# A change to a kernel

A Trainium2 kernel in raw Bass. Each change is traced through the code before it is run; then its result is given, and at the end why.

## The inputs

From the reference program:

~~~python
D_MODEL = 1024
BATCH = 1
SEQ = 128
DEPTH = 2
DEC_BATCH = 1
DEC_SEQ = 128
PAST_LEN = 128
GRID_W = 64
N_EVEN = (DEPTH + 1) // 2
N_ODD = DEPTH // 2
EPS = 1e-6
SSD_HEADS = 16
SSD_HEAD_DIM = 64
D_SSD = SSD_HEADS * SSD_HEAD_DIM
SSD_GROUPS = 2
SSD_STATE = 128
SSD_CONV = 5
SSD_CHUNK = 128
CONV_DIM = D_SSD + 2 * SSD_GROUPS * SSD_STATE
ATT_HEADS = 16
ATT_KV_HEADS = 4
ATT_REP = ATT_HEADS // ATT_KV_HEADS
ATT_HEAD_DIM = 64
D_ATT = ATT_HEADS * ATT_HEAD_DIM
ATT_KV_DIM = ATT_KV_HEADS * ATT_HEAD_DIM
WINDOW = 128
ATT_BLOCK = 128
ATT_SCALE = ATT_HEAD_DIM ** -0.5
ROPE_BASE = 10000.0
GLA_HEADS = 4
GLA_DK = D_MODEL // 2
GLA_DV = D_MODEL
GLA_HEAD_K = GLA_DK // GLA_HEADS
GLA_HEAD_V = GLA_DV // GLA_HEADS
GLA_LOWRANK = 16
GLA_GATE_NORM = 16.0
GLA_CHUNK = 64
N_EXPERT_GROUPS = 4
EXPERTS_PER_GROUP = 4
N_EXPERTS = N_EXPERT_GROUPS * EXPERTS_PER_GROUP
TOP_K = 2
D_EXPERT = 512
D_IN_EVEN = D_SSD + CONV_DIM + 2 * SSD_HEADS + D_ATT + 2 * ATT_KV_DIM
~~~

The reference program's inputs, by name, type and shape:

~~~text
x_prompt: float32 [1, 128, 1024]
x_sample: float32 [1, 128, 1024]
cache_k_attn: float32 [1, 1, 128, 4, 64]
cache_v_attn: float32 [1, 1, 128, 4, 64]
state_ssd_fwd: float32 [1, 1, 16, 64, 128]
state_ssd_bwd: float32 [1, 1, 16, 64, 128]
state_gla_fwd: float32 [1, 1, 4, 128, 256]
state_gla_bwd: float32 [1, 1, 4, 128, 256]
c: float32 [1, 1024]
c_ctx: float32 [1024]
w_ada: float32 [2, 1024, 6144]
b_ada: float32 [2, 6144]
norm_mix_w: float32 [2, 1024]
norm_ffn_w: float32 [2, 1024]
w_in_even: float32 [1, 1024, 4128]
conv_w: float32 [1, 5, 1536]
conv_b: float32 [1, 1536]
dt_bias_fwd: float32 [1, 16]
dt_bias_bwd: float32 [1, 16]
a_log_fwd: float32 [1, 16]
a_log_bwd: float32 [1, 16]
d_skip: float32 [1, 16]
ssd_norm_w: float32 [1, 1024]
attn_sink: float32 [1, 16]
w_out_even: float32 [1, 2048, 1024]
w_in_odd: float32 [1, 1024, 3104]
w_gk2_fwd: float32 [1, 16, 512]
b_gk_fwd: float32 [1, 512]
w_gk2_bwd: float32 [1, 16, 512]
b_gk_bwd: float32 [1, 512]
gla_norm_w: float32 [1, 256]
w_out_odd: float32 [1, 1024, 1024]
w_router_group: float32 [2, 1024, 4]
b_router_group: float32 [2, 4]
w_router_expert: float32 [2, 1024, 16]
b_router_expert: float32 [2, 16]
w_gate_exp: float32 [2, 16, 1024, 512]
w_up_exp: float32 [2, 16, 1024, 512]
w_down_exp: float32 [2, 16, 512, 1024]
final_norm_w: float32 [1024]
~~~

## The kernel

This version passes the check below. Parts that the changes do not touch are left out, as marked.

~~~python
from contextlib import ExitStack
import numpy as np
import concourse.bass as bass
from concourse import mybir
F32 = mybir.dt.float32
ACT = mybir.ActivationFunctionType
ALU = mybir.AluOpType
AX = mybir.AxisListType
P = 128
D = 1024
KT = D // P
T = 256
NS = 2
GRID_W = 64
# ... lines 15 to 23 left out
NE, FE = 16, 512
FT = FE // P
CHUNK = 2048
RING = 6
PER_EXPERT = 6
PAIRS = NE // 2
DEEP = 2 * PER_EXPERT
CAP = 64
PAIR_ORDER = [(a, c) for c in range(PER_EXPERT) for a in range(2)]
assert DEEP == 2 * RING and RING >= PER_EXPERT
# ... lines 34 to 39 left out
def constants():
# ... lines 41 to 46 left out
    c[MEAN_D] = 1.0 / D
    c[MEAN_V] = 1.0 / GV
    c[LE], c[GE], c[GT], c[LT] = k <= m, k >= m, k > m, k < m
    for n, cond in ((BLE, k <= m), (BGE, k >= m), (BGT, k > m), (BLT, k < m)):
        c[n] = (cond & same) / 16.0
    c[IOTA], c[IOTA + 1] = m - FAR, m + P - FAR
    quarter = 16
    inv = (np.float32(10000.0) ** (-np.arange(quarter, dtype=np.float32) / np.float32(quarter))).astype(np.float32)
    d = i % 64
    pos = np.where(d[:, None] < 32, m // GRID_W, m % GRID_W).astype(np.float32)
    ang = (pos * inv[d % quarter][:, None]).astype(np.float32)
    c[COS], c[SIN] = np.cos(ang), np.sin(ang)
    for q in range(P):
        if q % 32 < quarter:
            c[ROT][q + quarter, q] = -1.0
        else:
            c[ROT][q - quarter, q] = 1.0
    return np.ascontiguousarray(c.transpose(1, 0, 2))
DTX, DTA, DTT, DTE, DTU, DTL, DT, TE, WS = 0, 64, 128, 192, 256, 320, 384, 448, 480
CBM = 512
GSS, GRM = 400, 408
MX, NEGM, RSUM, SNKD, SNKE, RINV = 0, 16, 32, 48, 64, 80
(LG, GMAX, OHG, GEX, EPR, EL, EMX, OH1, P2, M2, OH2, DEN, GPR, LOC, EX, RMS, RTOK, CMB, VAL, VMX, SEL, RK, CNT, LBR) = \
    (0, 40, 48, 56, 64, 96, 104, 120, 128, 136, 144, 152, 156, 160, 168, 176, 180, 192, 224, 232, 256, 288, 320, 328)
HUGE = 1e30
def build(nc, A, O):
    with ExitStack() as ctx:
        def sb(name, shape):
            return ctx.enter_context(nc.sbuf_tensor(name, shape, F32))
        sems = {}
        def S(name):
            if name not in sems:
                sems[name] = ctx.enter_context(nc.semaphore(name))
            return sems[name]
        ring = sb("ring", [P, RING, CHUNK])
        cst = sb("cst", [P, NCONST, P])
        xT = sb("xT", [P, KT, T])
        hT = sb("hT", [P, KT, T])
        rows = sb("rows", [P, 2, P])
        feat = sb("feat", [P, 2 * P])
        csilu = sb("csilu", [P, KT, 32])
        mods = sb("mods", [P, 2, 48, NS])
        rstd = sb("rstd", [P, GH, T])
        conv = sb("conv", [P, CONV_TILES * (NS * (P + TAPS - 1) + T)])
        zs = sb("zs", [P, KT, T])
        yatt = sb("yatt", [P, KT, T])
        qT = sb("qT", [P, KT, T])
        kv = sb("kv", [P, NS, 512])
        xtok = sb("xtok", [P, NS, D])
        btok = sb("btok", [P, 2 * P])
        wide = sb("wide", [P, 6, 2048])
        wdt = sb("wdt", [P, KT, 32])
        wlr = sb("wlr", [P, KT, 32])
        wr = sb("wr", [P, 2, KT, 32])
        fold = sb("fold", [P, 32])
        br = sb("br", [P, 2, 20])
        dtb = sb("dtb", [P, 32])
        alog = sb("alog", [P, 32])
        dskb = sb("dskb", [P, HEADS])
        dsk = sb("dsk", [P, KT])
        sink = sb("sink", [P, HEADS])
        ckv = sb("ckv", [P, 2, 256])
        wg = sb("wg", [LOWRANK + 1, 2, 512])
        lr = sb("lr", [LOWRANK + 1, 2 * T])
        tiny = sb("tiny", [P, 1024])
        mean_row = sb("mean_row", [P, 32])
        need = ctx.enter_context(nc.sbuf_tensor("need", [P, 2], mybir.dt.int32))
        pref = sb("pref", [P, 4])
        eps = sb("eps", [P, 1])
        ps = ctx.enter_context(nc.psum_tensor("ps", [P, 8, 512], F32))
        zero = rows[:, :, :].rearrange("p a b -> p (a b)")
        def C(n):
            return cst[:, n, :]
        def W(i):
            return wide[:, i, :]
        xpf = conv[:, 0:CONV_TILES * NS * (P + TAPS - 1)]
        xpad = xpf.rearrange("p (a b c) -> p a b c", a=CONV_TILES, b=NS)
        hTf = hT[:, :, :].rearrange("p k t -> p (k t)")
        xbf = conv[:, CONV_TILES * NS * (P + TAPS - 1):]
        xbc = xbf.rearrange("p (k t) -> p k t", k=CONV_TILES)
# ... lines 127 to 133 stand in the diff
        ATT = xpf[:, 0:1024].rearrange("p (s h t) -> p s h t", s=NS, h=GH)
        ATB = xpf[:, 1024:2048].rearrange("p (s h t) -> p s h t", s=NS, h=GH)
        CT = W(0).rearrange("p (i t) -> p i t", i=PAIRS)
        DISP, DISW = W(2), W(3)
# ... lines 138 to 144 stand in the diff
        OUT_BANK = ((1, 2, 5, 6), (5, 6, 1, 2))
        STAT_BANK = {1: 0, 2: 0, 3: 0, 4: 4}
        TOK_BANK = (1, 2, 0, 3)
        TOK_ORDER = (0, 2, 1, 3)
        CT_BANK = (4, 5, 6, 4)
        O_HG = W(4)[:, 1024:1536].rearrange("p (k c) -> p k c", k=KT)
        O_ACT, O_SIL = W(5)[0:CAP, 512:1024], W(5)[0:CAP, 1024:1536]
        O_HT = W(4)[:, 1536:1792].rearrange("p (f c) -> p f c", f=FT)
        O_CT = W(5)[0:CAP, 1536:1792]
        O_DISP, O_DISW = W(5)[:, 1792:1920], W(5)[:, 1920:2048]
        O_YS = W(1)[0:CAP, 0:1024]
        def tk(s):
            return slice(s * P, (s + 1) * P)
        def heads(ap, n=HEADS):
            return ap.rearrange("p (h w) -> p h w", h=n)
        w_in = (A["w_in_even"][0], A["w_in_odd"][0])
        w_out = (A["w_out_even"][0], A["w_out_odd"][0])
        IN = ([1024 + 256 * i for i in range(6)] + [3616, 3872] + [256 * i for i in range(4)]
              + [2592 + 256 * i for i in range(4)],
              [256 * i for i in range(12)])
# ... lines 165 to 173 stand in the diff
                     ("a", 19), ("w", 15), ("a", 20), ("a", 21), ("a", 22), ("a", 23), ("o", 0), ("a", 24), ("a", 25),
                     ("a", 26), ("o", 1), ("a", 27), ("o", 2), ("a", 28), ("o", 3), ("a", 29), ("a", 30), ("a", 31)]
                  + [("o", c) for c in range(4, 8)] + [("a", i) for i in range(32, 40)]
                  + [("moe0", NE * PER_EXPERT), ("in1", len(IN[1])), ("out1", n_out), ("moe1", NE * PER_EXPERT)])
        for name, n in groups:
# ... lines 179 to 185 stand in the diff
                turn_of.append(uses[h])
                before.append(lately.get(h))
                lately[h] = at + j
            at += 1 if single else n
        for j in range(RING):
            before[pos["moe0"] + j] = pos["a", 29] if j < RING - 1 else pos["o", 7]
            before[pos["moe1"] + j] = pos["out1"] + (-1 if j < 4 else 0 if j == 4 else n_out - 1)
        def in_pos(l, j):
            return pos["in1"] + j if l else pos["w", j]
        def a_pos(i):
            return pos["a", i] if i >= 0 else pos["ada"] + KT + i
        def out_pos(c):
            return pos["out1"] + c
        def slot(n, k):
            return homes[home[n]].rearrange("p (k n) -> p k n", k=k)
        def wait_landed(pe, n, rounds=0):
            pe.wait_ge(S(f"landed{home[n]}"), rounds * 16 + 16 * turn_of[n])
        def stepper(eng, name):
            count = [0]
            def step(ins):
                count[0] += 1
                ins.then_inc(S(name), 1)
                eng.wait_ge(S(name), count[0])
            return step
        def row_order(x):
            return x.rearrange("c (p j) -> c p j", j=FT)
        def rows_of(x):
            return x.rearrange("c (j p) -> c p j", j=FT)
        AUX = {}
        for name, n in (("tok", 3), ("te", 1), ("seg", 8), ("st", 4), ("tok1", 2), ("seg1", 16), ("keys", 3)):
            for j in range(n):
                AUX[name, j] = len(AUX)
        def aux_bank(name, j):
            return 3 + AUX[name, j] % 2
        def w_bank(j):
            return 1 + (j % 4 if j < 6 else j % 2)
        GROUPS = 6
        P_EXP = [9, 18, 23, 28, 33, 38]
        def y_bank(s, h):
            return ((7, 0), (3, 4))[s][h // 2]
        def turned_bank(s, a):
            return ((5, 6), (7, 0))[s][a]
        def score_bank(g):
            return 3 if g % 2 else 5
        def group(g):
            return (8, 128, 8 * g) if g < 2 else (4, 256, 4 * (g - 2))
        def place(i, n):
            return (i % 2) * (n // 2) + i // 2
        def mm(pe, out, lhsT, rhs, first, last, shared=False):
            return pe.matmul(out, lhsT, rhs, start=first, stop=last, skip_group_check=shared)
        block = ctx.enter_context(nc.Block())
        @block.sync
        def _(sp):
            def load(n, src, k):
                sp.dma_start(slot(n, k), src).then_inc(S(f"landed{home[n]}"), 16)
            def wait_free(n):
                if before[n] is not None:
                    sp.wait_ge(S("slot_used"), before[n] + 1)
            def ada(i):
                n, (l, unit), k = a_pos(i), divmod((i + KT) // KT, 3), i % KT
                wait_free(n)
                sp.dma_start(homes[home[n]], A["w_ada"][l][k * P:(k + 1) * P, unit * UNIT:(unit + 1) * UNIT]).then_inc(S(f"landed{home[n]}"), 16)
            def out_load(c):
                n = pos["o", c]
                wait_free(n)
                load(n, w_out[0][1024 * (c // 4):1024 * (c // 4) + 1024, 256 * (c % 4):256 * (c % 4) + 256].rearrange("(k p) n -> p k n", p=P), KT)
            def w_in_load(l, j):
                n = in_pos(l, j)
                wait_free(n)
                load(n, w_in[l][:, IN[l][j]:IN[l][j] + 256].rearrange("(k p) n -> p k n", p=P), KT)
            sp.dma_start(cst[:, IDENT:MEAN_D + 1, :], A["consts"][:, IDENT:MEAN_D + 1, :]).then_inc(S("ident_in"), 16)
            for s, name in enumerate(("x_prompt", "x_sample")):
                sp.dma_start(xtok[:, s, :], A[name][0]).then_inc(S("x_in"), 16)
            for i in range(-KT, 0):
                ada(i)
            def expert(l, e, c):
# ... lines 262 to 270 stand in the diff
                elif name == "a":
                    if n == 34:
                        for m in range(RING - 1):
                            first_load(0, m)
                    if n == 38:
                        first_load(0, RING - 1)
                    ada(n)
                elif name == "o":
                    out_load(n)
            for l in range(2):
                if l:
                    for j in range(len(IN[1])):
                        w_in_load(1, j)
                    for j in range(n_out):
# ... lines 285 to 298 stand in the diff
                    sp.wait_ge(S("slot_used"), base + NE * PER_EXPERT)
                    with sp.Fori(0, NE) as e:
                        with sp.Fori(1, T // CAP) as r:
                            it = e * (T // CAP - 1) + r
                            for c in range(PER_EXPERT):
                                sp.wait_ge(S(f"o{l}_used"), it * PER_EXPERT + (c + 1 - PER_EXPERT))
                                sp.dma_start(ring[:, c, :], expert(l, e, c)).then_inc(S(f"o{l}_landed"), 16)
                    sp.wait_ge(S(f"o{l}_used"), (NE * (T // CAP - 1) + 1) * PER_EXPERT)
            for a in range(2):
                for s in range(NS):
                    sp.wait_ge(S("y_high" if a else "y_low"), s + 1)
                    sp.dma_start(O[s][0][:, 512 * a:512 * a + 512], xtok[:, s, 512 * a:512 * a + 512]).then_inc(S("y_stored"), 16)
            sp.wait_ge(S("y_stored"), 64)
        SET_UP = 7
        O_STEPS = 6
        SMALL = 16 * (7 + 8 + 2 + 1 + 4)
        PARTIAL = rstd[:, 1, :]
        @block.gpsimd
        def _(pool):
            def load(dst, src):
                pool.dma_start(dst, src).then_inc(S("small_in"), 16)
            def spread(src, n):
                return src.rearrange("(a n) -> a n", a=1).broadcast_to([P, n])
            pool.memset(wr[:, :, :, :], 0.0).then_inc(S("pad_zero"), 1)
            pool.wait_ge(S("slot_used"), KT)
            pool.memset(xpf, 0.0).then_inc(S("pad_zero"), 1)
            pool.wait_ge(S("pad_zero"), 1)
            load(wdt[:, :, :], w_in[0][:, 2560:2592].rearrange("(k p) n -> p k n", p=P))
            load(dtb[:, 0:16], spread(A["dt_bias_fwd"][0], 16))
            load(dtb[:, 16:32], spread(A["dt_bias_bwd"][0], 16))
            load(alog[:, 0:16], spread(A["a_log_fwd"][0], 16))
            load(alog[:, 16:32], spread(A["a_log_bwd"][0], 16))
            load(dskb[:, :], spread(A["d_skip"][0], 16))
            load(sink[:, :], spread(A["attn_sink"][0], 16))
            for l in range(2):
                load(wr[:, l, :, 0:4], A["w_router_group"][l].rearrange("(k p) n -> p k n", p=P))
                load(wr[:, l, :, 4:20], A["w_router_expert"][l].rearrange("(k p) n -> p k n", p=P))
                load(br[:, l, 0:4], spread(A["b_router_group"][l], 4))
                load(br[:, l, 4:20], spread(A["b_router_expert"][l], 16))
            load(ckv[:, 0, :], A["cache_k_attn"][0, 0].rearrange("t h d -> t (h d)"))
            load(ckv[:, 1, :], A["cache_v_attn"][0, 0].rearrange("t h d -> t (h d)"))
            load(wlr[:, :, :], w_in[1][:, 3072:3104].rearrange("(k p) n -> p k n", p=P))
            load(wg[0:16, 0, :], A["w_gk2_fwd"][0])
            load(wg[0:16, 1, :], A["w_gk2_bwd"][0])
            load(wg[16:17, 0, :], A["b_gk_fwd"])
            load(wg[16:17, 1, :], A["b_gk_bwd"])
            pool.wait_ge(S("dtA"), 1)
            pool.wait_ge(S("conv_done"), CONV_TILES)
            pool.wait_ge(S("consts_in"), 16)
            for n, (name, last) in enumerate((("", 0), ("seg", 3), ("seg", 7), ("seg1", 7))):
                if n:
                    pool.wait_ge(S("aux_raw"), AUX[name, last] + 1)
                a0 = DTA + 16 * n
                pool.tensor_tensor(heads(U), C(GE if n % 2 else LE)[:, None, :].broadcast_to([P, HEADS, P]),
                                   tiny[:, a0:a0 + 16][:, :, None].broadcast_to([P, HEADS, P]),
                                   ALU.mult).then_inc(S("U_ready"), 1)
            pool.wait_ge(S("proj_free"), 8)
            pool.wait_ge(S("small_in"), SMALL)
            pool.wait_ge(S("ssd_stored"), 32)
            for n, keys in enumerate((kv[:, 0, 0:256], kv[:, 1, 0:256], ckv[:, 0, :])):
                pool.tensor_copy(W(5)[:, n * 512:(n + 1) * 512].rearrange("p (j a d) -> p j a d", j=KVH, a=2),
                                 keys.rearrange("p (j d) -> p j d", j=KVH)[:, :, None, :].broadcast_to([P, KVH, 2, 64])).then_inc(S("keys_twice"), 1)
            for l in range(2):
                if l:
                    pool.wait_ge(S("gy_turned"), 4)
                    pool.wait_ge(S("mods"), 6)
                else:
                    pool.wait_ge(S("yss"), 1)
                    pool.wait_ge(S("aux_out"), len(AUX))
                    pool.wait_ge(S("mods"), 3)
                pool.tensor_copy(XG[:, :, T:T + NS], mods[:, l, 24:24 + KT, :]).then_inc(S("xg_shift"), 1)
                for k in range(KT):
                    pool.wait_ge(S("x_ready"), (2 * l + 1) * KT + k + 1)
                    pool.tensor_tensor(XG[:, k, 0:T].rearrange("p (s t) -> p s t", s=NS), xT[:, k, :].rearrange("p (s t) -> p s t", s=NS),
                                       mods[:, l, 32 + k, :][:, :, None].broadcast_to([P, NS, P]), ALU.mult).then_inc(S("xg"), 1)
                for a in range(2):
                    pool.wait_ge(S("h_mult"), 2 * l + a + 1)
                    pool.tensor_tensor(hT[:, 4 * a:4 * a + 4, tk(1)], hT[:, 4 * a:4 * a + 4, tk(1)],
                                       mods[:, l, 24 + 4 * a:28 + 4 * a, 1:2].broadcast_to([P, 4, P]), ALU.add).then_inc(S("h_sample"), 1)
            for k in range(KT):
                pool.wait_ge(S("x_ready"), 4 * KT + k + 1)
                pool.tensor_tensor(XG[:, k, 0:T], xT[:, k, :], feat[:, FINN + k:FINN + k + 1].broadcast_to([P, T]), ALU.mult).then_inc(S("xg"), 1)
        @block.tensor
        def _(pe):
            def used(ins):
                ins.then_inc(S("slot_used"), 1)
# ... lines 385 to 395 left out
            def narrow(i, w):
# ... lines 397 to 400 left out
                last.then_inc(S("parts"), 1)
            def ada(i):
# ... lines 403 to 406 left out
                for j in range(4):
                    last = mm(pe, ps[32 * j:32 * j + 32, 7, :], csilu[:, k, :], homes[home[n]][:, j * 512:(j + 1) * 512], k == 0, k == KT - 1)
# ... lines 409 to 432 left out
            def piece_by_k(n, b, i, also=None):
                wait_landed(pe, n)
                for k in range(KT):
                    wait_h(i, k)
                    if also is not None:
                        part = mm(pe, ps[32 * (k % 4):32 * (k % 4) + 32, 0, 0:T], also[:, k, :], hT[:, k, :], k < 4, k >= 4)
                        if k == KT - 1:
                            part.then_inc(S("parts"), 1)
# ... lines 441 to 443 left out
            def router_sums(l, k):
# ... lines 445 to 452 left out
                if k == KT - 1:
                    last.then_inc(S("parts"), 1)
            def half(n, b, m, src, by_token=False):
                if m == 0:
                    wait_landed(pe, n)
                for k in range(KT):
                    if n >= pos["o", 4] and n <= pos["o", 7] and m == 0:
                        pe.wait_ge(S("yatt"), GROUPS if k >= 6 else GROUPS - 1)
# ... lines 461 to 471 left out
            def even():
                def w_half(j, m):
                    if m == 0 and j >= 4:
                        pe.wait_ge(S("proj_free"), j - 3 if j < 6 else j - 1)
                    half(pos["w", j], w_bank(j), m, hT, j in (6, 7))
# ... lines 477 to 479 left out
                def out_half(c, m):
# ... lines 481 to 485 left out
                    half(pos["o", c], 0 if c < 4 else OUT_BANK[0][c - 4], m, yatt if c >= 4 else zs)
# ... lines 487 to 504 left out
                for j in range(6):
                    if j:
                        w_in(j)
                    else:
                        piece_by_k(pos["w", 0], w_bank(0), 0)
# ... lines 510 to 521 left out
                def tok(name, j, tiles, s):
                    b = aux(name, j)
                    for i, k in enumerate(tiles):
# ... lines 525 to 622 left out
                def scores(g):
# ... lines 624 to 630 left out
                    if g >= 2:
                        pe.wait_ge(S("yatt"), g - 1)
                    pe.wait_ge(S("aux_out"), len(AUX))
                    for i in range(nh):
                        h = h0 + i
                        r, j, i = 64 * (h % 2), (h // 4) * P, place(i, nh)
                        if g < 2:
                            last = mm(pe, ps[:, sb0 + i // 4, (i % 4) * P:(i % 4 + 1) * P], qT[r:r + 64, h // 2, tk(0)], KTC[r:r + 64, j:j + P], True, True)
                        else:
                            mm(pe, ps[:, sb0 + i // 2, (i % 2) * T:(i % 2) * T + P], qT[r:r + 64, h // 2, tk(1)], KTP[r:r + 64, j:j + P], True, True)
# ... lines 641 to 678 left out
                for b in range(2):
                    last = mm(pe, ps[:, 3 + b, :], C(ROT), qT[:, 4 * b:4 * b + 4, tk(1)], True, True)
# ... lines 681 to 729 left out
            def odd():
# ... lines 731 to 750 left out
                def outputs(s):
                    pe.wait_ge(S("gatt"), 2)
                    pe.wait_ge(S("state"), 6 if s else 3)
                    for h in range(GH):
# ... lines 755 to 765 left out
                        for n, (ch, q, st) in enumerate(sorted(terms, key=lambda x: x[0])):
# ... lines 767 to 835 left out
                def out(c):
                    for m in range(2):
                        half(out_pos(c), OUT_BANK[1][c], m, yatt)
# ... lines 839 to 842 left out
                out(2)
                tail(2)
                tail(3)
                out(3)
                for k in range(4, KT):
                    tail(k)
            def moe(l):
                def fill(i0, i1):
                    for i in range(i0, i1):
                        if l == 0:
                            ada(i)
                fill(32, 33)
                pe.wait_ge(S("parts_copied"), 2 * l + 2)
                for s in range(NS):
                    mm(pe, ps[:, 4, 32 * s:32 * s + 32], PARTS2[:, tk(s)], fold[:, :], True, True)
                for s in range(NS):
                    last = mm(pe, ps[:, 4, 64 + 32 * s:96 + 32 * s], PARTS2[:, T + s:T + s + 1].broadcast_to([P, P]), fold[:, :], True, True)
                last.then_inc(S("logits"), 1)
                fill(33, 34)
                spread(2 * l + 1)
                fill(34, 36)
                for n, g in enumerate(TOK_ORDER):
                    s, a = g // 2, g % 2
                    if s:
                        pe.wait_ge(S("h_sample"), 2 * l + a + 1)
                    else:
                        pe.wait_ge(S("h_prompt"), 8 * l + 4 * a + 4)
                    for k in range(4):
                        last = turn(ps[:, TOK_BANK[n], k * P:(k + 1) * P], hT[:, 4 * a + k, tk(s)])
                    last.then_inc(S("htok_raw"), 1)
                    if n == 1:
                        fill(36, 37)
                fill(37, 38)
                pe.wait_ge(S("sel"), l + 1)
                sel = [tiny[:, SEL + 16 * s:SEL + 16 * s + 16] for s in range(NS)]
                mm(pe, ps[:, 6, 0:16], C(LT), sel[0], True, True)
                mm(pe, ps[:, 6, 16:32], C(ONES), sel[0], True, False)
                mm(pe, ps[:, 6, 16:32], C(LT), sel[1], False, True)
                mm(pe, ps[:, 6, 32:48], C(ONES), sel[0], True, False)
                mm(pe, ps[:, 6, 32:48], C(ONES), sel[1], False, True).then_inc(S("rank_raw"), 1)
                fill(38, 39)
                base = pos[f"moe{l}"]
                def gate_or_up(bank, xs, n0, wait, mark, gathered=None):
                    na = len(xs)
                    for c in range(2):
                        if gathered is not None:
                            pe.wait_ge(S("hg_begun" if c == 0 else "hg"), gathered[c])
                        for a in range(na):
                            wait(n0 + c * na + a)
                        for k in range(4):
                            for a, x in enumerate(xs):
                                last = mm(pe, ps[a * CAP:(a + 1) * CAP, bank, :], x[:, 4 * c + k, :], slot(n0 + c * na + a, 4)[:, k, :],
                                          c == 0 and k == 0, c == 1 and k == 3)
                                if k == 3:
                                    mark(last)
                def down(bank, xs, n0, wait, mark):
                    na = len(xs)
                    for c in range(2):
                        for a in range(na):
                            wait(n0 + c * na + a)
                        for k in range(2):
                            for b in range(2):
                                for a, x in enumerate(xs):
                                    last = mm(pe, ps[a * CAP:(a + 1) * CAP, bank + b, :], x[:, 2 * c + k, :],
                                              slot(n0 + c * na + a, 2)[:, k, b * 512:(b + 1) * 512], c == 0 and k == 0, c == 1 and k == 1)
                                    if k == 1 and b == 1:
                                        mark(last)
                def gather(q, m, bank=0):
                    for s in range(NS):
                        if q == 0 and m == 0:
                            pe.wait_ge(S("disp"), 2 * l + s + 1)
                        for k in range(4 * m, 4 * m + 4):
                            last = mm(pe, ps[:, bank + k % 4 // 2, (k % 2) * T:(k % 2 + 1) * T], xtok[:, s, k * P:(k + 1) * P],
                                      DISP[:, q * T + s * D:(q + 1) * T + s * D], s == 0 and k % 2 == 0, s == 1, shared=True)
                    last.then_inc(S("gathered"), 1)
                def scatter(i, begin=False, end=False):
                    for m in range(KT):
                        last = mm(pe, ps[:, 4 + m // 2, (m % 2) * T:(m % 2 + 1) * T], YS[:, m * P:(m + 1) * P],
                                  CT[:, bass.ds(i, 1), :], begin and m % 2 == 0, False, shared=True)
                        if end and m % 2:
# ... lines 923 to 930 stand in the diff
                    gate_or_up(2, x, base, wait, used, (2 * l + 2, 14 * l + 2) if first else None)
                    if first:
                        if l == 0:
                            ada_turn(5)
                        pe.wait_ge(S("dispw"), l + 1)
                        turn_weights(0)
                        turn_weights(1)
                    gate_or_up(3, x, base + 4, wait, used)
                    if first:
                        turn_weights(2)
                        turn_weights(3)
                    if first:
                        pe.wait_ge(S("ct"), 4 * l + 4)
                    else:
                        pe.wait_ge(S("ys"), done * 2)
                    if not final:
                        gather(i // 2 + 1, i % 2)
                    pe.wait_ge(S("hact"), done + 1)
                    for f in range(FT):
                        last = turn(ps[:, 2, f * P:(f + 1) * P], HACT[:, f * P:(f + 1) * P])
                    last.then_inc(S("ht_raw"), 1)
                    if begin:
                        pe.wait_ge(S("mods"), 6)
                    if not first:
                        scatter(i - 1, begin)
                    pe.wait_ge(S("ht"), done + 1)
                    if not final:
                        pe.wait_ge(S("hg"), 14 * l + 2 * i + 4)
                    down(0, [HT[:, :, a * CAP:(a + 1) * CAP] for a in range(2)], base + 8, wait, used)
                def turn_weights(q):
                    if q == 3:
                        pe.wait_ge(S("ct"), 4 * l + 1)
                    for i in range(4 * q, 4 * q + 4):
                        last = turn(ps[:, CT_BANK[q], (i % 4) * P:(i % 4 + 1) * P], DISW[:, (i % 2) * D + (i // 2) * P:(i % 2) * D + (i // 2 + 1) * P])
                    last.then_inc(S("ct_raw"), 1)
                pe.wait_ge(S("htok"), 4 * l + 4)
                gather(0, 0, 2)
                gather(0, 1)
                fill(39, 40)
                for i in range(PAIRS):
                    pair(i, first=i == 0, final=i >= PAIRS - 2, begin=i == 1)
                pe.wait_ge(S("ys"), (l + 1) * PAIRS * 2)
                scatter(PAIRS - 1, end=True)
                pe.wait_ge(S("need"), l + 1)
                most = pe.value_load(need[0:1, l:l + 1], min_val=0, max_val=T)
                with pe.If(most > CAP):
                    pe.sem_inc(S(f"o{l}_used"), PER_EXPERT)
                    with pe.Fori(0, NE) as e:
                        with pe.Fori(1, T // CAP) as r:
                            it = e * (T // CAP - 1) + r
                            def wait(n):
                                pe.wait_ge(S(f"o{l}_landed"), it * (16 * PER_EXPERT))
                            def mark(ins):
                                ins.then_inc(S(f"o{l}_used"), 1)
                            pe.wait_ge(S(f"o{l}_v"), it * O_STEPS + (1 - O_STEPS))
                            for k in range(KT):
                                for s in range(NS):
                                    last = mm(pe, ps[:, 0, k * CAP:(k + 1) * CAP], xtok[:, s, k * P:(k + 1) * P],
                                              O_DISP[:, s * CAP:(s + 1) * CAP], s == 0, s == 1)
                            last.then_inc(S(f"o{l}_p"), 1)
                            for s in range(NS):
                                last = mm(pe, ps[0:CAP, 1, tk(s)], O_DISW[:, s * CAP:(s + 1) * CAP], C(IDENT), True, True)
                            last.then_inc(S(f"o{l}_p"), 1)
                            pe.wait_ge(S(f"o{l}_v"), it * O_STEPS + (3 - O_STEPS))
                            gate_or_up(2, [O_HG], 0, wait, mark)
                            gate_or_up(3, [O_HG], 2, wait, mark)
                            pe.wait_ge(S(f"o{l}_v"), it * O_STEPS + (4 - O_STEPS))
                            for f in range(FT):
                                last = mm(pe, ps[:, 1, f * CAP:(f + 1) * CAP], O_ACT[:, f * P:(f + 1) * P], cst[0:CAP, IDENT, 0:CAP], True, True)
                            last.then_inc(S(f"o{l}_p"), 1)
                            pe.wait_ge(S(f"o{l}_v"), it * O_STEPS + (5 - O_STEPS))
                            down(2, [O_HT], 4, wait, mark)
                            pe.wait_ge(S(f"o{l}_v"), it * O_STEPS)
                            for m in range(KT):
                                last = mm(pe, ps[:, 4 + m // 2, (m % 2) * T:(m % 2 + 1) * T], O_YS[:, m * P:(m + 1) * P],
                                          O_CT, False, False, shared=True)
                            last.then_inc(S(f"o{l}_p"), 1)
            pe.wait_ge(S("csilu"), 2)
            for i in range(-KT, 0):
                ada(i)
# ... lines 1011 to 1014 left out
            moe(0)
            odd()
            moe(1)
# ... lines 1018 to 1026 left out
        def _(act):
# ... lines 1028 to 1044 left out
            def norm(i):
# ... lines 1046 to 1061 left out
                if i % 2:
                    for k in range(KT):
                        act.wait_ge(S("h_mult"), i + k // 4)
# ... lines 1065 to 1076 left out
            def even():
                load(cst[:, MEAN_D + 1:, :], A["consts"][:, MEAN_D + 1:, :], "consts_in")
                for d, name in enumerate(("state_ssd_fwd", "state_ssd_bwd")):
                    load(W(2)[:, d * D:(d + 1) * D].rearrange("p (i n) -> p i n", i=8),
                         A[name][0, 0].rearrange("(i a) q n -> (a q) i n", a=2), "h0_in")
                def evac(j):
                    act.wait_ge(S("slot_used"), pos["w", j] + 1)
# ... lines 1084 to 1087 left out
                    dst, src = ((xpad[:, 2 * j:2 * j + 2, :, 2:2 + P], b.rearrange("p (a s t) -> p a s t", a=2, s=NS)) if j < 6 else
                                (kv[:, :, (j - 6) * 256:(j - 5) * 256], b2) if j < 8 else
                                (zs[:, 2 * (j - 8):2 * (j - 8) + 2, :], b2) if j < 12 else
                                (qT[:, 2 * (j - 12):2 * (j - 12) + 2, :], b2))
# ... lines 1092 to 1152 left out
                act.activation(zs[:, :, :], zs[:, :, :], ACT.Silu).then_inc(S("z_silu"), 1)
                evac(12)
                for n, dst in enumerate((KTC, KTL, KTP)):
                    aux("keys", n, dst, ACT.Copy)
                act.wait_ge(S("y_gated"), 1)
                act.activation(W(4), zs[:, :, :].rearrange("p k t -> p (k t)"), ACT.Square).then_inc(S("ysq"), 1)
# ... lines 1159 to 1178 left out
                def att_out(g):
# ... lines 1180 to 1182 left out
                    act.activation(yatt[:, k:k + n, tk(g // 2 if g < 2 else 1)], ps[:, score_bank(g), 0:n * P].rearrange("p (a t) -> p a t", a=n),
                                   ACT.Copy).then_inc(S("yatt"), 1)
# ... lines 1185 to 1204 left out
            def odd():
                for d, name in enumerate(("state_gla_fwd", "state_gla_bwd")):
                    load(W(5)[:, d * D:(d + 1) * D].rearrange("p (h v) -> p h v", h=GH),
                         A[name][0, 0].rearrange("h k v -> k h v"), "s0_in")
                def evac(j):
                    act.wait_ge(S("slot_used"), in_pos(1, j) + 1)
                    b2 = ps[:, 1 + j % 2, :].rearrange("p (a t) -> p a t", a=2)
                    dst, f = ((qT[:, 2 * j:2 * j + 2, :], ACT.Copy) if j < 2 else
                              (kv[:, :, (j - 2) * 256:(j - 1) * 256], ACT.Copy) if j < 4 else
                              (xtok[:, :, (j - 4) * 256:(j - 3) * 256], ACT.Copy) if j < 8 else
                              (zs[:, 2 * (j - 8):2 * (j - 8) + 2, :], ACT.Silu))
# ... lines 1216 to 1219 left out
                def rms(s):
                    act.wait_ge(S("gy_raw"), s + 1)
                    for h in range(GH):
                        act.activation(kvf[:, h * GV:(h + 1) * GV], ps[:, y_bank(s, h), (h % 2) * GV:(h % 2 + 1) * GV], ACT.Square,
# ... lines 1224 to 1233 left out
                for a, x in enumerate(halves):
                    act.wait_ge(S("gate_abs"), 2 * a + 2)
                    act.activation(x, x, ACT.Exp, scale=-1.0).then_inc(S("gate_exp"), 1)
                for a, x in enumerate(halves):
# ... lines 1238 to 1262 left out
            def moe(l):
                for n, g in enumerate(TOK_ORDER):
                    act.wait_ge(S("htok_raw"), 4 * l + n + 1)
# ... lines 1266 to 1271 left out
                base = pos[f"moe{l}"]
                def hg(n):
                    act.wait_ge(S("gathered"), l * PAIRS + n + 1)
                    act.activation(W(4 - n // 2 % 2)[:, (n % 2) * 1024:(n % 2) * 1024 + 512], ps[:, 0 if n else 2, :], ACT.Copy).then_inc(S("hg" if n else "hg_begun"), 1)
                def ys(i):
                    act.wait_ge(S("slot_used"), i * (2 * PER_EXPERT) + (base + 12))
                    act.activation(YS[:, 0:512], ps[:, 0, :], ACT.Copy).then_inc(S("ys"), 1)
                def pair(i, first=False, final=False):
                    done = i + (l * PAIRS)
# ... lines 1281 to 1285 left out
                    act.wait_ge(S("slot_used"), i * (2 * PER_EXPERT) + (base + 4))
# ... lines 1287 to 1292 left out
                    act.wait_ge(S("ht_raw"), done + 1)
                    act.activation(HT, ps[:, 2, :].rearrange("p (f c) -> p f c", f=FT), ACT.Copy).then_inc(S("ht"), 1)
# ... lines 1295 to 1299 left out
                for i in range(PAIRS):
                    pair(i, first=i == 0, final=i >= PAIRS - 2)
                ys(PAIRS - 1)
                act.wait_ge(S("need"), l + 1)
                most = act.value_load(need[0:1, l:l + 1], min_val=0, max_val=T)
                with act.If(most > CAP):
                    with act.Fori(1, NE * (T // CAP - 1) + 1) as it:
                        act.wait_ge(S(f"o{l}_used"), it * PER_EXPERT + 2)
                        act.activation(O_SIL, ps[0:CAP, 2, :], ACT.Silu).then_inc(S(f"o{l}_a"), 1)
            def ada_copy(unit):
                act.wait_ge(S("slot_used"), a_pos(unit * KT - 1) + 1)
# ... lines 1311 to 1314 left out
            moe(0)
# ... lines 1316 to 1318 left out
            moe(1)
            norm(4)
        @block.vector
        def _(dve):
# ... lines 1323 to 1345 left out
            def fold_copy(n):
                dve.wait_ge(S("parts"), n)
                dve.tensor_copy(PARTIAL, ps[:, 0, 0:T]).then_inc(S("parts_copied"), 1)
            def ada_copy(unit):
                dve.wait_ge(S("slot_used"), a_pos(unit * KT - 1) + 1)
# ... lines 1351 to 1391 left out
            def router_norm(l):
                dve.wait_ge(S("parts"), 2 * l + 2)
# ... lines 1394 to 1401 left out
                for a in range(2):
                    dve.wait_ge(S("xg"), 8 * l + 4 * a + 4)
                    tt(hT[:, 4 * a:4 * a + 4, :], XG[:, 4 * a:4 * a + 4, 0:T], ps[:, 5, 0:T][:, None, :].broadcast_to([P, 4, T]), ALU.mult).then_inc(S("h_mult"), 1)
# ... lines 1405 to 1429 left out
            def even():
# ... lines 1431 to 1508 left out
                tt(zs[:, :, :], zs[:, :, :], xbc[:, 0:KT, :], ALU.mult).then_inc(S("y_gated"), 1)
                ada_mods(2)
                def ssd_norm():
                    dve.wait_ge(S("yrms"), 1)
                    step(dve.reciprocal(rstd[:, 1, :], rstd[:, 1, :]))
                    for k in range(KT):
                        last = stt(zs[:, k, :], zs[:, k, :], feat[:, SSDN + k:SSDN + k + 1], rstd[:, 1, :], ALU.mult, ALU.mult)
# ... lines 1516 to 1526 left out
                def rope_q():
# ... lines 1528 to 1531 left out
                    step(tt(q8, qT[:, :, tk(1)], C(COS)[:, None, :].broadcast_to([P, KT, P]), ALU.mult))
# ... lines 1533 to 1560 left out
                def add_out(c):
                    dve.wait_ge(S("slot_used"), pos["o", c] + 1)
# ... lines 1563 to 1605 left out
            def odd():
# ... lines 1607 to 1617 left out
                for s in range(NS):
                    dve.wait_ge(S("gk_turned"), s + 1)
                    dve.tensor_copy(qT[:, 4:8, tk(s)], ps[:, (7, 0)[s], :].rearrange("p (h t) -> p h t", h=GH)).then_inc(S("gk_copied"), 1)
                dve.wait_ge(S("gk_copied"), 2)
                dve.wait_ge(S("proj_free"), 16 + 4)
                for c in range(4):
# ... lines 1624 to 1627 left out
                    step(stt(h4(3), qT[:, 0:4, tk(s)], GLA_SCALE, h4(1), ALU.mult, ALU.mult))
                    tt(h4(4), qT[:, 4:8, tk(s)], h4(2), ALU.mult).then_inc(S("qk_ready"), 1)
# ... lines 1630 to 1647 left out
                for n, (s, d, ch) in enumerate(COMBOS):
# ... lines 1649 to 1676 left out
                def gate_outputs(s, a):
                    dve.wait_ge(S("gy_turned"), 2 * s + a + 1)
                    dve.wait_ge(S("proj_free"), 28 if a else 26)
                    for v in range(2):
                        i = slice(4 * a + v, 4 * a + v + 3, 2)
                        stt(yatt[:, i, tk(s)], ps[:, turned_bank(s, a), :].rearrange("p (i t) -> p i t", i=4)[:, v:v + 3:2, :],
                            feat[:, GLAN + v:GLAN + v + 1], zs[:, i, tk(s)], ALU.mult, ALU.mult).then_inc(S("gyn"), 1)
# ... lines 1684 to 1690 left out
                for c in range(n_out):
                    dve.wait_ge(S("slot_used"), out_pos(c) + 1)
# ... lines 1693 to 1707 left out
            def moe(l):
# ... lines 1709 to 1731 left out
                base = pos[f"moe{l}"]
                def hg(n):
                    dve.wait_ge(S("gathered"), l * PAIRS + n + 1)
                    dve.tensor_copy(W(4 - n // 2 % 2)[:, (n % 2) * 1024 + 512:(n % 2) * 1024 + 1024], ps[:, 1 if n else 3, :]).then_inc(S("hg" if n else "hg_begun"), 1)
                def dispatch(e0, e1, s0, s1):
                    return tt(DISP.rearrange("p (s e c) -> p s e c", s=NS, e=NE)[:, s0:s1, e0:e1],
                              cst[:, IOTA, None, 0:CAP].broadcast_to([P, (s1 - s0) * (e1 - e0), CAP]).rearrange("p (s e) c -> p s e c", s=s1 - s0),
                              t2(RK, 16)[:, s0:s1, e0:e1, None].broadcast_to([P, s1 - s0, e1 - e0, CAP]), ALU.is_equal)
                def weighted(s):
                    return tt(DISW[:, s * D:(s + 1) * D].rearrange("p (e c) -> p e c", e=NE), DISP[:, s * D:(s + 1) * D].rearrange("p (e c) -> p e c", e=NE),
                              tiny[:, CMB + 16 * s:CMB + 16 * s + 16][:, :, None].broadcast_to([P, NE, CAP]), ALU.mult)
# ... lines 1743 to 1746 left out
                for s in range(NS):
                    step(dispatch(4, NE, s, s + 1))
# ... lines 1749 to 1765 left out
                def ys(i):
                    dve.wait_ge(S("slot_used"), i * (2 * PER_EXPERT) + (base + 12))
                    dve.tensor_copy(YS[:, 512:1024], ps[:, 1, :]).then_inc(S("ys"), 1)
                def pair(i, first=False, final=False):
                    done = i + (l * PAIRS)
                    if not first:
                        ys(i - 1)
                    dve.wait_ge(S("sil"), done + 1)
                    dve.wait_ge(S("slot_used"), i * (2 * PER_EXPERT) + (base + 8))
# ... lines 1775 to 1777 left out
                for i in range(PAIRS):
                    pair(i, first=i == 0, final=i >= PAIRS - 2)
                ys(PAIRS - 1)
                dve.wait_ge(S("need"), l + 1)
                most = dve.value_load(need[0:1, l:l + 1], min_val=0, max_val=T)
                with dve.If(most > CAP):
                    with dve.Fori(0, NE) as e:
                        with dve.Fori(1, T // CAP) as r:
# ... lines 1786 to 1798 left out
                            dve.wait_ge(S(f"o{l}_used"), it * PER_EXPERT + 4)
                            tt(rows_of(O_ACT), row_order(O_SIL), row_order(ps[0:CAP, 3, :]), ALU.mult).then_inc(S(f"o{l}_v"), 1)
                            dve.wait_ge(S(f"o{l}_p"), it * 4 + (3 - 4))
                            dve.tensor_copy(O_HT, ps[:, 1, 0:T].rearrange("p (f c) -> p f c", f=FT)).then_inc(S(f"o{l}_v"), 1)
                            dve.wait_ge(S(f"o{l}_used"), it * PER_EXPERT + PER_EXPERT)
# ... lines 1804 to 1808 left out
            moe(0)
            norm(2)
            odd()
            moe(1)
# ... lines 1813 to 1820 left out
def kernel(**inputs):
# ... lines 1822 to 1831 left out
    outs = [nc.dram_tensor(f"out_{i}_dram", shape, F32, kind="ExternalOutput").ap() for i, shape in enumerate(_OUTS)]
# ... lines 1833 to 1835 left out
~~~

## The check

Each version is built for the chip and then run in the instruction-level simulator with its race detector on. The run must end, and the outputs must be finite and agree with the reference within bounds. A version can fail by a data race, a semaphore race, a deadlock, NaN or inf, wrong values, a read of memory that it has not written, or a refusal by the build. The simulator fills memory that was never written with NaN and refuses most reads of bytes that still belong to an earlier tile.

## Change 1, to the kernel above

~~~diff
--- before.py
+++ after.py
@@ -127,7 +127,7 @@
         yaf = yatt[:, :, :].rearrange("p k t -> p (k t)")
         kvf = kv[:, :, :].rearrange("p s n -> p (s n)")
         homes = ([ring[:, i, :] for i in range(RING)] + [conv[:, i * CHUNK:(i + 1) * CHUNK] for i in range(3)]
-                 + [x[:, :, :].rearrange("p k t -> p (k t)") for x in (qT, zs, yatt)])
+                 + [x[:, :, :].rearrange("p k t -> p (k t)") for x in (qT, zs, yatt)] + [W(5), hTf])
         U = xpf[:, 0:2048]
         KTC, KTL, KTP = xpf[:, 0:512], xpf[:, 512:1024], xpf[:, 1024:1536]
         QR, KR = xpf[:, 1536:2560], xpf[:, 2560:3072]
@@ -138,7 +138,7 @@
         HG = [W(b).rearrange("p (k c) -> p k c", k=KT) for b in (4, 3)]
         YS = W(1)[:, 1024:2048]
         HACT, SIL = W(1)[:, 0:FE], W(1)[:, FE:2 * FE]
-        HT = W(5)[:, 0:FE].rearrange("p (f c) -> p f c", f=FT)
+        HT = kvf[:, 0:FE].rearrange("p (f c) -> p f c", f=FT)
         XG = wide[:, :, :].rearrange("p a n -> p (a n)")[:, 4 * 2048:4 * 2048 + KT * (T + NS)].rearrange("p (k t) -> p k t", k=KT)
         PARTS2 = rstd[:, 0:2, :].rearrange("p a t -> p (a t)")[:, 0:T + NS]
         GATT_BANK, REST_BANK = (5, 6, 7, 0), (7, 0, 3, 4)
@@ -165,9 +165,11 @@
         n_out = w_out[1].shape[0] // 256
         UNIT = 2048
         asum = rstd[:, 2:4, :].rearrange("p a t -> p (a t)")
+        HOMES = DEEP + 2
+        EXPERT_HOMES = [(RING + j) % DEEP for j in range(DEEP)] + [DEEP, DEEP + 1]
         pos, at = {}, 0
         home, turn_of, before = [], [], []
-        lately, uses, small = {}, [0] * DEEP, 0
+        lately, uses, small = {}, [0] * HOMES, 0
         groups = ([("ada", KT)] + [(x, j) for j in range(8) for x in "wa"]
                   + [("w", 8), ("a", 8), ("a", 9), ("w", 9), ("a", 10), ("a", 11), ("w", 10), ("a", 12), ("a", 13),
                      ("w", 11), ("a", 14), ("a", 15), ("w", 12), ("w", 13), ("a", 16), ("a", 17), ("w", 14), ("a", 18),
@@ -179,7 +181,7 @@
             single = len(name) == 1
             pos[(name, n) if single else name] = at
             for j in range(1 if single else n):
-                h = (RING + j) % DEEP if name[:3] == "moe" else small if small < DEEP else small % RING
+                h = EXPERT_HOMES[j % HOMES] if name[:3] == "moe" else small if small < DEEP else small % RING
                 small += name[:3] != "moe"
                 home.append(h)
                 uses[h] += 1
@@ -262,9 +264,10 @@
                 src = A[("w_gate_exp", "w_up_exp", "w_down_exp")[c // 2]][l].rearrange("e (p k) f -> p e (k f)", p=P)
                 return src[:, bass.ds(e, 1), (c % 2) * CHUNK:(c % 2 + 1) * CHUNK].rearrange("p a n -> p (a n)")
             def first_load(l, n):
-                m, (a, c) = pos[f"moe{l}"] + n, PAIR_ORDER[n]
-                wait_free(m)
-                sp.dma_start(homes[home[m]], expert(l, a, c)).then_inc(S(f"landed{home[m]}"), 16)
+                m, i, (a, c) = pos[f"moe{l}"] + n, n // DEEP, PAIR_ORDER[n % DEEP]
+                if n < DEEP:
+                    wait_free(m)
+                sp.dma_start(homes[home[m]], expert(l, 2 * i + a, c)).then_inc(S(f"landed{home[m]}"), 16)
             for name, n in groups[1:]:
                 if name == "w":
                     w_in_load(0, n)
@@ -285,14 +288,15 @@
                         wait_free(out_pos(j))
                         load(out_pos(j), w_out[1][:, 256 * j:256 * j + 256].rearrange("(k p) n -> p k n", p=P), KT)
                 base = pos[f"moe{l}"]
-                def pair_loads(i):
-                    for n, (a, c) in enumerate(PAIR_ORDER):
-                        sp.wait_ge(S("slot_used"), i * DEEP + (base + n + 1 - DEEP))
-                        sp.dma_start(homes[home[base + n]], expert(l, i * 2 + a, c)).then_inc(S(f"landed{home[base + n]}"), 16)
                 for n in sorted(range(0 if l else RING, DEEP), key=lambda n: before[base + n]):
                     first_load(l, n)
-                with sp.Fori(1, PAIRS) as i:
-                    pair_loads(i)
+                sp.wait_ge(S("h_mult"), 2 * l + 2)
+                first_load(l, DEEP)
+                sp.wait_ge(S("htok_raw"), 4 * l + 4)
+                first_load(l, DEEP + 1)
+                for n in range(HOMES, NE * PER_EXPERT):
+                    sp.wait_ge(S("slot_used"), base + n + 1 - HOMES)
+                    first_load(l, n)
                 sp.wait_ge(S("need"), l + 1)
                 most = sp.value_load(need[0:1, l:l + 1], min_val=0, max_val=T)
                 with sp.If(most > CAP):
@@ -923,8 +927,8 @@
                             last.then_inc(S("summed"), 1)
                 def pair(i, first=False, final=False, begin=False):
                     def wait(n):
-                        wait_landed(pe, n, i)
-                    done = i + (l * PAIRS)
+                        wait_landed(pe, n)
+                    done, base = i + l * PAIRS, pos[f"moe{l}"] + i * DEEP
                     x = [HG[i // 2 % 2][:, :, (i % 2) * P + a * CAP:(i % 2) * P + (a + 1) * CAP] for a in range(2)]
                     if not first:
                         pe.wait_ge(S("hg"), 14 * l + 2 * min(i + 1, PAIRS - 1))
~~~

### Trace

1. The diff, hunk by hunk.
 - `homes` grows from 12 to 14 regions: index 12 is `W(5)`, index 13 is `hTf`.
 - `HT` moves from `W(5)[:, 0:FE]` to `kvf[:, 0:FE]`.
 - `HOMES` is 14; `EXPERT_HOMES` is 6..11, 0..5, 12, 13; `uses` grows to match, and the expert home becomes `EXPERT_HOMES[j % HOMES]`.
 - `first_load` accepts any n from 0 to 95 and calls `wait_free` only below 12.
 - The `Fori` over pairs on the SP queue becomes two guarded loads plus a Python loop over n = 14..95.
 - `pair` on PE gets a local `base` of `pos + i * DEEP` and waits without `rounds`.

2. Names and shapes. `kvf` is defined just above `homes`, and `hTf` earlier still. `W(5)` and `hTf` are each [128, 2048] F32, the same as a `CHUNK` of the ring, so `slot(n, 4)` and `slot(n, 2)` split them as before. `kvf` has 1024 columns, so `[:, 0:512]` splits into 4 by 128. `expert(l, 2 * i + a, c)` now gets an integer e. For n=95, i=7 and `PAIR_ORDER[11]=(1,5)`, so e=15 and c=5, which is in bounds. No SBUF is added; there are two more semaphores, `landed12` and `landed13`.

3. Is the load matched to the slot PE reads? Pair i reads positions base+12i .. base+12i+11 in the order gate c0 a0, a1, c1 a0, a1, then up, then down. That is `PAIR_ORDER`. n=12 is pair 1, a=0, c=0, home 12. n=14 is pair 1, a=0, c=1, home `EXPERT_HOMES[0]`=6. n=95 has 95%14=11, so home 5. Loader and reader both use `home[base+n]`, so they agree.

4. Do the landed counts agree? `turn_of` is the running use count of the home, and `wait_landed` waits for 16 times it. Formerly one turn was reused with `rounds`; now each position has its own. Homes 12 and 13 get j=12,26,40,54,68,82 and 13,...,83, six turns in layer 0; layer 1 starts at turn 7, value 112. Two loads of one home are never in flight together: load n waits for `base + n + 1 - HOMES`, meaning position n-14 is used, and PE used it only after its landing. The Trainium skill's DMA page warns about two DMAs in flight on one semaphore, and this wait excludes that.

5. Is `slot_used` still in position order? Marks come at k==3 (gate, up) or k==1, b==1 (down), a ascending, c ascending, so the count after position p is p+1. For n=14 the threshold is base+1, position 0, home 6. For n=50 it is base+37, position 36, 36%14=8, and 50%14=8. For n=95 it is base+82, position 81, 81%14=11. Each threshold frees exactly the home about to be written. The Trainium skill's TensorE page says matmuls complete in program order, so the count covers all earlier reads.

6. Do the later groups still see the right `before`? Layer 0's last twelve positions, 84..95, have j%14 = 0..11, and under the old 12-home map j%12 was also 0..11. So homes 0..11 have the same last expert users, and the `in1` loads keep their thresholds. The overrides of `before` cover j=0..5 only, still homes 6..11. Positions j=6..11 are still homes 0..5. In layer 1 the `before` of homes 12 and 13 is not consulted, since n>=12 skips `wait_free`.

7. Is the first load of home 12 safe? `XG` starts at column 4*2048 and is 8*258=2064 long, so it covers `W(4)` and the first 16 columns of `W(5)`. Its readers ahead of this load are the DVE multiplies and, apparently, the PE router sums, whose body is left out. SP waits `h_mult >= 2l+2`, both multiplies of that layer. Before them DVE waits `parts >= 2l+2`, incremented by the last router matmul at k==KT-1. Pool writes all of `XG` before the second multiply, by `xg >= 8l+8`. So these readers and writers are behind the wait. The attention keys in `W(5)` were read before `aux_out` reached its full count, on which layer 0's `XG` waits.

8. Is the first load of home 13 safe? hT is multiplied by DVE, shifted by Pool (sample half) and by ACT (prompt half), then transposed by PE. SP waits `htok_raw >= 4l+4`, incremented after the fourth group. Those groups waited for `h_prompt` up to 8l+8 and `h_sample` up to 2l+2. Every printed writer is finished, and PE's transposes are the last printed reads. The experts then read `xtok` through `gather`, not hT.

9. What touches the two regions afterwards? ACT's `odd` loads `state_gla` into `W(5)`, but only after `ys(7)`, which waits `slot_used >= 7*12 + base + 12 = base+96`: every expert matmul is done. DVE's `ys(7)` has the same threshold before `norm(2)`, so a norm that rewrites hT on either engine follows it. The overflow buffers `O_ACT`, `O_SIL`, `O_CT`, `O_DISP`, `O_DISW` lie in `W(5)` but are written after the same `ys(7)` on those engines. The final `XG` writes wait on `x_ready`, past the last scatter. That closes.

10. Is `kvf[:, 0:512]` free while `HT` uses it? Writer: ACT `activation(HT, ...)` after `ht_raw`. Reader: PE `down` after `ht`. For pair i, ACT first waits `slot_used >= 12i + base + 4`, past pair i-1's down matmuls, so the reuse is ordered. In layer 0 the attention reads of kv feed `yatt` and then `x_ready`, before the MoE. In `odd`, ACT's `evac` rewrites kv after its `ys(7)`. The `rms` scratch in kvf precedes layer 1's MoE on the same engine with a long semaphore chain between. A DMA store from kv, if one exists, would be in lines left out.

11. Does SP deadlock? Layer 0: positions 66..71 are a34..a39, and homes 0..5 wait for them, so `first_load(0, 11)` needs `slot_used` 72, given by `fill(39, 40)`, which depends on no expert load. Then `h_mult` 2 and `htok_raw` 4 are already met, because PE runs those transposes before that fill. n=14 needs pair 0's first use, and n=0..11 have already been issued. Layer 1: loads 0..11 precede the `h_mult >= 4` wait, which comes from the router and not from any expert load. In the loop, load n waits for position n-14, whose inputs were issued earlier. No cycle.

12. Do the neighbours of the removed lines keep their waits? The old loop waited for position n-12; the new one waits for n-14, matched to two more homes. The wait for `base + NE * PER_EXPERT` remains inside the overflow branch. ACT and DVE keep the outer `base`; PE's `pair` assigns its own before using it, and its nested `wait` takes an absolute position. `scatter`, `gather` and `ct` waits do not use `base`.

13. Remaining doubt: the bodies of `ada_copy`, part of the DVE router code and the ACT stores are left out, so a scratch use of `W(5)` columns above 512 or a late store out of kv cannot be excluded; nothing printed shows one.

14. Weighing: no fault follows from the printed lines. The riskiest new access is the DMA into `W(5)` while the tail of `XG` lies there, closed by `sp.wait_ge(S("h_mult"), 2 * l + 2)` behind DVE's `parts` wait. Next is the load into hT, closed by `htok_raw`. The forecast is a pass, with the left-out readers of `W(5)` and kv as the residual risk of a data race.

Verdict before the run: it passes the check (chance of passing: 77 in 100).

### Result

The version passed the check. It also gave the right result on a Trainium2 chip.

## Why change 1 passed

A near version failed with a data race:

~~~text
RaceCondition: Single-core race (core 0)
READ(wide) without proper synchronization with prior op WRITE(wide) that updates landed12 to 112, but this READ only waited on landed12 >= 96. The prior op is SDMA packets on HWDGE queue of SP (qSPDynamicHW) engines 0,1,2,3,4,5,6,7,8,9,10,11,12,13,14,15 (#199 on engine 0).
Prior Instruction I-502 :  SP DMACopy wait:S[parts]>=4 out=[dt.float32@wide_set+10240:[[12288, 128], [1, 2048]]] in=[dt.float32@in_w_gate_exp_dram_set+9437184:[[4096, 128], [1, 2048]]] queue=qSPDynamicHW mode=Copy oob_is_err=True cce_op=AluOpType.bypass single_packet=False ant_dge_precooked=True  update:S[landed12]+=16
[cut]
~~~

From that version to this one:

~~~diff
--- before.py
+++ after.py
@@ -291,5 +291,5 @@
                 for n in sorted(range(0 if l else RING, DEEP), key=lambda n: before[base + n]):
                     first_load(l, n)
-                sp.wait_ge(S("parts"), 2 * l + 2)
+                sp.wait_ge(S("h_mult"), 2 * l + 2)
                 first_load(l, DEEP)
                 sp.wait_ge(S("htok_raw"), 4 * l + 4)
~~~

The tightest place is the first load of home 12, `W(5)`. `XG` starts at column 8192 and is 8*258 = 2064 long, so it ends at 10256, 16 columns inside `W(5)`, which starts at 10240. DVE's second multiply reads `XG[:, 4:8, 0:T]`, and its k=7 slice spans 9998 to 10254, so 14 of its columns are the new home's.

`sp.wait_ge(S("h_mult"), 2 * l + 2)` holds the load until that multiply has completed. It also covers the matmuls counted by `parts`, since DVE waits `parts` at `2 * l + 2` before multiplying.

The near version waited on `parts` itself. That only starts DVE, so SP and DVE were released by the same event. Its message shows `S[parts]>=4`, hence l=1, and a write at `wide_set+10240`. Home 12 has six turns in layer 0 (96), so 112 is layer 1's first load. The reader is not named; likely it is that multiply. In layer 0 the load was likely safe even then: `first_load(0, 11)` needs a39 used, and PE runs `fill(39, 40)` after the transposes of hT.

The rule comes from the message and code: a load over old data that compute engines read must be ordered after the last of those reads, not just after what that reader waits for.

The trace in hindsight. The forecast was right. Step 7 decided it: it found the 16 columns of `XG` in `W(5)` and placed both multiplies behind `h_mult`; step 8 does the same for hT with `htok_raw`. Step 7 ("apparently, the PE router sums") and step 10 ("a DMA store from kv, if one exists") rested on left-out bodies, and step 13 kept the store open. The run settles for the simulator that no such access races with the new loads; the chip's right result shows no harm in that run.

To carry over. When a buffer becomes a new load target, compute where views laid over its neighbours end, and make the load wait for a count that shows the last reader complete, checked in each layer separately.
